# A change to a kernel

A Trainium2 kernel in Tile. Each change is traced through the code before it is run; then its result is given, and at the end why.

## The reference

~~~python
import jax, jax.numpy as jnp
from jax import lax
import numpy as np
D_MODEL = 1024
BATCH = 1
SEQ = 2048
DEPTH = 1
HEAD_DIM = 64
D_MIX = D_MODEL
D_RWKV = D_MIX // 2
D_FOX = D_MIX - D_RWKV
H_RWKV = D_RWKV // HEAD_DIM
H_FOX = D_FOX // HEAD_DIM
DECAY_LORA = 64
AAA_LORA = 64
Q_BLOCK = 128
NORM_EPS = 1e-6
GN_EPS = 64e-5
RW_COLS = 3 * D_RWKV + DECAY_LORA + AAA_LORA
FOX_COLS = 3 * D_FOX + H_FOX
GATE_COLS = D_MIX
D_IN_PROJ = RW_COLS + FOX_COLS + GATE_COLS
kernel_name = "hymba_rwkv7_fox_hybrid"
def rmsnorm(x, g, eps=NORM_EPS):
    xf = x.astype(jnp.float32)
    y = xf * lax.rsqrt(jnp.mean(xf * xf, axis=-1, keepdims=True) + eps)
    return (y * g.astype(jnp.float32)).astype(x.dtype)
def rwkv7_branch(p, mu, w_up, w0, a_up, a0, k_k, k_a, r_k, gn_g, gn_b):
    B, S, _ = p.shape
    dt = p.dtype
    prev = jnp.pad(p, ((0, 0), (1, 0), (0, 0)))[:, :-1]
    p = p + (prev - p) * mu
    r = p[..., 0:D_RWKV]
    k = p[..., D_RWKV:2 * D_RWKV]
    v = p[..., 2 * D_RWKV:3 * D_RWKV]
    wl = p[..., 3 * D_RWKV:3 * D_RWKV + DECAY_LORA]
    al = p[..., 3 * D_RWKV + DECAY_LORA:]
    w = w0 + jnp.tanh(wl) @ w_up
    w = (-jax.nn.softplus(-w) - 0.5).astype(jnp.float32)
    decay = jnp.exp(-jnp.exp(w))
    a = jax.nn.sigmoid(a0 + al @ a_up)
    hs = lambda t: t.reshape(B, S, H_RWKV, HEAD_DIM)
    kk = hs(k * k_k).astype(jnp.float32)
    kk = kk / jnp.maximum(jnp.sqrt(jnp.sum(kk * kk, axis=-1, keepdims=True)), 1e-12)
    k = k * (1.0 + (a - 1.0) * k_a)
    r_h, k_h, v_h, a_h, w_h = hs(r), hs(k), hs(v), hs(a), decay.reshape(B, S, H_RWKV, HEAD_DIM)
    to_time = lambda t: jnp.swapaxes(t.astype(jnp.float32), 0, 1)
    xs = (to_time(r_h), to_time(w_h), to_time(k_h), to_time(v_h), to_time(kk), to_time(a_h))
    def step(state, inp):
        rt, wt, kt, vt, kkt, at = inp
        sa = jnp.einsum('bhvk,bhk->bhv', state, -kkt)
        state = (state * wt[:, :, None, :]
                 + sa[..., :, None] * (kkt * at)[..., None, :]
                 + vt[..., :, None] * kt[..., None, :])
        yt = jnp.einsum('bhvk,bhk->bhv', state, rt)
        return state, yt
    s0 = jnp.zeros((B, H_RWKV, HEAD_DIM, HEAD_DIM), jnp.float32)
    _, y = lax.scan(step, s0, xs)
    y = jnp.swapaxes(y, 0, 1)
    mean = jnp.mean(y, axis=-1, keepdims=True)
    var = jnp.mean(jnp.square(y - mean), axis=-1, keepdims=True)
    y = ((y - mean) * lax.rsqrt(var + GN_EPS)).reshape(B, S, D_RWKV)
    y = y * gn_g.astype(jnp.float32) + gn_b.astype(jnp.float32)
    bonus = jnp.sum((r_h * k_h * r_k).astype(jnp.float32), axis=-1, keepdims=True) * v_h.astype(jnp.float32)
    y = y + bonus.reshape(B, S, D_RWKV)
    return y.astype(dt)
def fox_branch(p, b_f, q_g, k_g):
    B, S, _ = p.shape
    dt = p.dtype
    heads = lambda t: t.reshape(B, S, H_FOX, HEAD_DIM).transpose(0, 2, 1, 3)
    q = rmsnorm(heads(p[..., 0:D_FOX]), q_g)
    k = rmsnorm(heads(p[..., D_FOX:2 * D_FOX]), k_g)
    v = heads(p[..., 2 * D_FOX:3 * D_FOX])
    fl = p[..., 3 * D_FOX:]
    log_f = jax.nn.log_sigmoid((fl + b_f).astype(jnp.float32))
    c = jnp.cumsum(log_f, axis=1).transpose(0, 2, 1)
    scale = HEAD_DIM ** -0.5
    nb = S // Q_BLOCK
    q_blk = q.reshape(B, H_FOX, nb, Q_BLOCK, HEAD_DIM).transpose(2, 0, 1, 3, 4)
    c_blk = c.reshape(B, H_FOX, nb, Q_BLOCK).transpose(2, 0, 1, 3)
    pos = jnp.arange(S, dtype=jnp.int32)
    pos_blk = pos.reshape(nb, Q_BLOCK)
    kf = k.astype(jnp.float32)
    vf = v.astype(jnp.float32)
    def attend(args):
        qb, cb, pb = args
        s = jnp.einsum('bhqd,bhkd->bhqk', qb.astype(jnp.float32), kf) * scale
        s = s + cb[..., :, None] - c[:, :, None, :]
        mask = pos[None, :] <= pb[:, None]
        s = jnp.where(mask[None, None], s, -jnp.inf)
        prob = jax.nn.softmax(s, axis=-1)
        return jnp.einsum('bhqk,bhkd->bhqd', prob, vf).astype(dt)
    o = lax.map(attend, (q_blk, c_blk, pos_blk))
    return o.transpose(1, 0, 3, 2, 4).reshape(B, S, D_FOX)
def setup_inputs(seed: int = 0) -> dict:
    key = jax.random.key(seed)
    ks = jax.random.split(key, 20)
    f32 = jnp.float32
    n = lambda k, shape, s: (jax.random.normal(k, shape, f32) * s)
    L = DEPTH
    return {
        "x": jax.random.normal(ks[0], (BATCH, SEQ, D_MODEL), f32),
        "norm_g": 1.0 + n(ks[1], (L, D_MODEL), 0.02),
        "w_in": n(ks[2], (L, D_MODEL, D_IN_PROJ), D_MODEL ** -0.5),
        "rw_mu": jax.random.uniform(ks[3], (L, RW_COLS), f32, 0.0, 1.0),
        "rw_w_up": n(ks[4], (L, DECAY_LORA, D_RWKV), 0.5 * DECAY_LORA ** -0.5),
        "rw_w0": jax.random.uniform(ks[5], (L, D_RWKV), f32, -5.0, -0.5),
        "rw_a_up": n(ks[6], (L, AAA_LORA, D_RWKV), 0.5 * AAA_LORA ** -0.5),
        "rw_a0": n(ks[7], (L, D_RWKV), 0.1),
        "rw_k_k": 0.85 + n(ks[8], (L, D_RWKV), 0.05),
        "rw_k_a": 1.0 + n(ks[9], (L, D_RWKV), 0.05),
        "rw_r_k": n(ks[10], (L, H_RWKV, HEAD_DIM), 0.1),
        "rw_gn_g": 1.0 + n(ks[11], (L, D_RWKV), 0.02),
        "rw_gn_b": n(ks[12], (L, D_RWKV), 0.01),
        "fox_q_g": 1.0 + n(ks[13], (L, HEAD_DIM), 0.02),
        "fox_k_g": 1.0 + n(ks[14], (L, HEAD_DIM), 0.02),
        "fox_b_f": 3.0 + n(ks[15], (L, H_FOX), 0.5),
        "w_out": n(ks[16], (L, D_MIX, D_MODEL), D_MIX ** -0.5),
        "final_g": 1.0 + n(ks[17], (D_MODEL,), 0.02),
    }
def reference(x, norm_g, w_in, rw_mu, rw_w_up, rw_w0, rw_a_up, rw_a0, rw_k_k, rw_k_a, rw_r_k,
              rw_gn_g, rw_gn_b, fox_q_g, fox_k_g, fox_b_f, w_out, final_g):
    for l in range(DEPTH):
        h = rmsnorm(x, norm_g[l])
        p = h @ w_in[l]
        p_rw = p[..., :RW_COLS]
        p_fox = p[..., RW_COLS:RW_COLS + FOX_COLS]
        gate = p[..., RW_COLS + FOX_COLS:]
        y_rw = rwkv7_branch(p_rw, rw_mu[l], rw_w_up[l], rw_w0[l], rw_a_up[l], rw_a0[l],
                            rw_k_k[l], rw_k_a[l], rw_r_k[l], rw_gn_g[l], rw_gn_b[l])
        y_fox = fox_branch(p_fox, fox_b_f[l], fox_q_g[l], fox_k_g[l])
        y = jnp.concatenate([y_rw, y_fox], axis=-1) * jax.nn.silu(gate)
        x = x + y @ w_out[l]
    return rmsnorm(x, final_g)
_first_inputs = setup_inputs
def setup_inputs(seed=0):
    import zlib
    import numpy as np
    out = dict(_first_inputs(seed))
    spreads = {}
    factors = {'norm_g': 3.089,
     'rw_w_up': 4.879,
     'rw_a0': 3.382,
     'rw_k_k': 3.781,
     'rw_gn_g': 7.181,
     'rw_gn_b': 8.0,
     'fox_q_g': 8.0,
     'fox_k_g': 8.0,
     'fox_b_f': 3.916,
     'final_g': 2.875}
    for name, (base, spread) in spreads.items():
        noise = np.random.default_rng([zlib.crc32(name.encode()), seed]).standard_normal(out[name].shape)
        drawn = base * np.exp(spread * noise) if base else spread * noise
        out[name] = __import__('jax').numpy.asarray(drawn.astype(out[name].dtype))
    for name, factor in factors.items():
        out[name] = (out[name] * factor).astype(out[name].dtype)
    return out
_narrow_inputs = setup_inputs
def setup_inputs(seed=0):
    out = dict(_narrow_inputs(seed))
    wider = {'rw_k_k': 3.98, 'rw_gn_g': 4.44, 'rw_gn_b': 8.22, 'fox_b_f': 6.97, 'final_g': 3.23}
    for name, times in wider.items():
        mean = out[name].mean()
        out[name] = (mean + times * (out[name] - mean)).astype(out[name].dtype)
    return out
_drawn_inputs = setup_inputs
def setup_inputs(seed=0):
    import zlib
    import numpy as np
    out = dict(_drawn_inputs(seed))
    spreads = {}
    factors = {}
    for name, (base, spread) in spreads.items():
        noise = np.random.default_rng([zlib.crc32(name.encode()), seed]).standard_normal(out[name].shape)
        drawn = base * np.exp(spread * noise) if base else spread * noise
        out[name] = __import__('jax').numpy.asarray(drawn.astype(out[name].dtype))
    for name, factor in factors.items():
        out[name] = (out[name] * factor).astype(out[name].dtype)
    return out
~~~

## The kernel

This version passes the check below. Parts that the changes do not touch are left out, as marked.

~~~python
import math
from contextlib import ExitStack
from functools import partial
import concourse.bass as bass
import concourse.tile as tile
from concourse import mybir
from concourse.masks import make_identity
F32 = mybir.dt.float32
F32R = mybir.dt.float32r
F16 = mybir.dt.float16
BF16 = mybir.dt.bfloat16
I32 = mybir.dt.int32
# ... lines 13 to 15 left out
PSUM = bass.MemoryType.PSUM
DRAM = bass.MemoryType.DRAM
S = 2048
DM = 1024
HD = 64
TB = 512
NB = S // TB
KT = DM // 128
# ... lines 24 to 28 left out
LN16 = math.log(16.0)
GS = 32.0
W_AT, F_FROM, F_STEP, I_AT, I_END, F_PRE, F_POST = 2, 0, 1, 1, 2, 0, 0
F_A, F_B = 5, 20
# ... lines 33 to 38 stand in the diff
PH_K, PL_K = 2, 1
VS = 2.0 ** -20
HR = ((0, 64), (64, 128))
def hymba_body(tc, x, norm_g, w_in, rw_mu, rw_w_up, rw_w0, rw_a_up, rw_a0, rw_k_k, rw_k_a, rw_r_k,
               rw_gn_g, rw_gn_b, fox_q_g, fox_k_g, fox_b_f, w_out, final_g, out):
    nc = tc.nc
    def pool(ctx, name, bufs=1, **kw):
        return ctx.enter_context(tc.tile_pool(name=name, bufs=bufs, reuse_waits="tile", **kw))
    ctx = ExitStack()
    with ctx:
        cp = pool(ctx, "const")
        dr = pool(ctx, "dram", space=DRAM)
        def dram(name, shape, dt=F32):
            return dr.tile(shape, dt, name=name)
        d_ga = dram("d_ga", [512, 32, 128])
        d_gl = dram("d_gl", [4, 128, 32, 128])
        d_ar = dram("d_ar", [4, 128, 32, 64])
        d_nk = dram("d_nk", [4, 128, 32, 128])
# ... lines 57 to 64 stand in the diff
        d_gate = dram("d_gate", [1024, S])
        d_nc = dram("d_nc", [8, S])
        d_yf = dram("d_yf", [S, 512])
        def ctile(name, shape, dt=F32):
            return cp.tile(shape, dt, name=name)
        ident = ctile("ident", [128, 128])
        make_identity(nc, ident)
        nhalf = ctile("nhalf", [128, 8])
        nc.vector.memset(nhalf, -0.5)
        def pcol(src, n, name):
            t = ctile(name, [128, n])
            nc.sync.dma_start(t, src.rearrange("o (j p) -> p (o j)", p=128))
# ... lines 77 to 79 left out
        def halves(hi, lo, x):
            nc.scalar.activation(hi, x, AF.Copy)
            nc.gpsimd.tensor_tensor(lo, x, hi.bitcast(F32), ALU.subtract)
# ... lines 83 to 85 left out
        def ts(out_, in_, a, op0, b=None, op1=None, eng=None):
            e = eng or nc.vector
            if b is None:
                e.tensor_scalar(out_, in_, a, None, op0)
            else:
                e.tensor_scalar(out_, in_, a, b, op0, op1)
        def derived(name, src, a, op0, b=None, op1=None):
            t = ctile(name, list(src.shape))
            ts(t, src, a, op0, b, op1)
            return t
        gab_c = ctile("gab_c", [128, 8])
        nc.vector.scalar_tensor_tensor(gab_c, g_c, -1.0, g_c, ALU.mult, ALU.max)
        gam = ctile("gam", [128, 4, 32])
        fl = ctile("fl", [128, 8, 16])
        iscv = ctile("iscv", [128, 8])
        mk = ctile("mk", [128, 128])
        nc.gpsimd.memset(mk, 1.0)
        for r0, r1 in HR:
# ... lines 104 to 106 left out
        eps_gn = ctile("eps_gn", [128, 1])
# ... lines 108 to 112 left out
        ps_f = pool(hctx, "ps_f", B_F, space=PSUM, side="right")
        hT = []
        def load_x_block(b, xp, psx):
            hh = hp.tile([128, KT, TB], F16, name=f"hhi{b}", tag="hhi", bufs=4)
            hl = hp.tile([128, KT, TB], F16, name=f"hlo{b}", tag="hlo", bufs=4)
            x2 = xp.tile([128, 2, DM], F32, name=f"x2{b}", tag="mab" if b == 1 else "z", bufs=2 if b == 1 else 1)
            for j in range(4):
                t0 = b * TB + j * 128
                if j < 2:
                    xt = x2[:, j, :]
                else:
                    xt = xp.tile([128, DM], F32, name=f"xt{b}_{j}", tag=("mu", "tv")[j % 2])
                nc.sync.dma_start(xt, x[0, t0:t0 + 128, :])
# ... lines 126 to 132 left out
                for g in range(2):
                    pt = psx.tile([128, 4, 128], F32, name=f"xp{b}_{j}_{g}", tag="r")
# ... lines 135 to 137 left out
                    gs, js = slice(g * 4, g * 4 + 4), slice(j * 128, j * 128 + 128)
# ... lines 139 to 141 left out
        def pow2_scale(name, mx, n, pl, tag=""):
            e = pl.tile([128, n], I32, name="pe_" + name, tag=f"pe{n}{tag}")
            sc = pl.tile([128, n], F32, name="sc_" + name, tag=f"sc{n}{tag}")
            isc = pl.tile([128, n], F32, name="is_" + name, tag=f"is{n}{tag}", bufs=2)
            ts(e, mx.bitcast(I32), 23, ALU.logical_shift_right)
            ts(e, e, 25, ALU.max)
            ts(sc.bitcast(I32), e, -1, ALU.mult, 268, ALU.add)
            ts(sc.bitcast(I32), sc.bitcast(I32), 23, ALU.logical_shift_left)
            ts(e, e, -24, ALU.add)
            ts(isc.bitcast(I32), e, 23, ALU.logical_shift_left)
            return sc, isc
        def prep_w(n, c0, tag, oh, ol, isc_out):
            wr = wp.tile([128, KT, 128], F32, name="wr_" + n, tag="wr" + tag, bufs=2 if tag == "f" else 1)
            nc.sync.dma_start(wr, w_in[0, :, c0:c0 + 128].rearrange("(k p) n -> p k n", p=128))
            w3 = wr.rearrange("q k (g c) -> q (k g) c", c=64)
            am = wp.tile([128, KT, 2], F32, name="am_" + n, tag="am" + tag)
            amf = am.rearrange("q k g -> q (k g)")
            nc.vector.tensor_reduce(amf, w3, AX.X, ALU.max, apply_absolute_value=True)
            nc.vector.tensor_tensor(am, am, gab_c.unsqueeze(2).to_broadcast([128, KT, 2]), ALU.mult)
# ... lines 161 to 164 left out
            sc, isc = pow2_scale(n, ma, 2, wp, tag)
            nc.vector.tensor_copy(isc_out, isc)
            nc.vector.tensor_tensor(am, g_c.unsqueeze(2).to_broadcast([128, KT, 2]),
                                    sc.unsqueeze(1).to_broadcast([128, KT, 2]), ALU.mult)
            nc.vector.tensor_tensor(w3, w3, amf.unsqueeze(2).to_broadcast([128, 2 * KT, 64]), ALU.mult)
            nc.scalar.activation(oh, wr, AF.Copy)
            nc.gpsimd.tensor_tensor(ol, wr, oh, ALU.subtract)
        def load_tiles(name, offs):
            iall = wp.tile([128, 6], F32, name="ia_" + name, tag="ia", bufs=2)
            ws = []
            for i, c0 in enumerate(offs):
                wh = wp.tile([128, KT, 128], F16, name=f"wh_{name}{i}", tag="wh", bufs=3)
                wl = wp.tile([128, KT, 128], F16, name=f"wl_{name}{i}", tag="wl", bufs=3)
                prep_w(f"{name}{i}", c0, "r", wh, wl, iall[:, 2 * i:2 * i + 2])
                ws.append((wh, wl))
            return ws, iall
        def load_w(name, offs, extra=None):
            wh = wp.tile([128, KT, 386], F16, name="fh_" + name, tag="fh", bufs=2)
            wl = wp.tile([128, KT, 386], F16, name="fl_" + name, tag="fl", bufs=2)
            iall = wp.tile([128, 6], F32, name="ja_" + name, tag="ja", bufs=2)
            for i, c0 in enumerate(offs):
                cs = slice(128 * i, 128 * i + 128)
                prep_w(f"{name}{i}", c0, "f", wh[:, :, cs], wl[:, :, cs], iall[:, 2 * i:2 * i + 2])
            if extra is not None:
                for dst, src in ((wh, extra[0]), (wl, extra[1])):
                    nc.gpsimd.tensor_copy(dst[:, :, 384:386], src)
# ... lines 191 to 196 left out
        def proj_T(name, ps, wh, wl, o, b):
            hh, hl = hT[b]
            n = 0
            for kt in range(KT):
                for a, h in ((wh, hh), (wh, hl), (wl, hh)):
                    nc.tensor.matmul(ps, a[:, kt, o:o + 128], h[:, kt, :], start=n == 0, stop=n == 3 * KT - 1)
                    n += 1
            return ps
# ... lines 205 to 211 stand in the diff
            fm = F("fm", "fm", (128, 8))
            nc.vector.tensor_reduce(fm, wf.rearrange("q k n -> q n k"), AX.X, ALU.max, apply_absolute_value=True)
            fa = F("fa", "fa", (128, 8))
            nc.gpsimd.partition_all_reduce(fa, fm, 128, bass.bass_isa.ReduceOp.max)
            fsc, fisc = pow2_scale("f", fa, 8, fp)
            nc.vector.tensor_tensor(wf, wf, fsc.unsqueeze(1).to_broadcast([128, KT, 8]), ALU.mult)
            wfh = F("wfh", "wfh", (128, KT, 8), F16)
            wfl = F("wfl", "wfl", (128, KT, 8), F16)
# ... lines 220 to 246 stand in the diff
            pc = slice(p * 128, p * 128 + 128)
            wh, wl, isc = w
            nc.vector.tensor_copy(iscv[:, fs], isc[:, 4:6])
            iq = F(f"iq{p}", "iq", (128, 4), bufs=2)
            nc.vector.tensor_copy(iq, isc[:, 0:4])
            i2 = F(f"i2{p}", "i2", (128, 4), bufs=2)
            nc.vector.scalar_tensor_tensor(i2, iq, 1.0 / HD, iq, ALU.mult, ALU.mult)
            for b in range(NB):
                u = f"{p}_{b}"
                t0 = b * TB
                hh, hl = hT[b]
# ... lines 258 to 265 stand in the diff
                    n = 0
                    js = slice(j * 128, j * 128 + 128)
                    for kt in range(KT):
# ... lines 269 to 275 stand in the diff
                    nc.vector.tensor_tensor(st, st, i2, ALU.mult)
                    ts(st, st, 1e-6, ALU.add)
                    rt = F(f"fr{u}_{j}", "fr", (128, 4), bufs=2)
                    nc.gpsimd.tensor_tensor(rt, st, nhalf[:, 0:4], ALU.pow)
                    nc.vector.tensor_tensor(rt, rt, iq, ALU.mult)
                    nc.vector.tensor_tensor(qk, ps[:, 0:256].rearrange("q (a c) -> q a c", a=4),
                                            rt.unsqueeze(2).to_broadcast([128, 4, 64]), ALU.mult)
                    pv = ps[:, 256:384].rearrange("q (a c) -> q a c", a=2)
# ... lines 284 to 293 stand in the diff
                yield
        def gate_proj(n0, nn, w):
            wh, wl, isc = w
            ic = col_scale(f"g{n0}", isc, nn, "f")
            ich = wp.tile([128, nn], F32, name=f"ich{n0}", tag="ich", bufs=2)
            ts(ich, ic, 0.5, ALU.mult)
            for i in range(nn):
# ... lines 301 to 307 stand in the diff
                            nc.scalar.preload_act_table_set("natural_log_exp_and_others")
                    else:
                        nc.scalar.activation(g, ps, AF.Tanh, scale=ich[:, i:i + 1])
# ... lines 311 to 317 stand in the diff
        def group_w(i, fw):
            kind, n = groups[i]
            if kind == "f":
                c, fs = OFF_FOX + n * 128, slice(2 * n, 2 * n + 2)
                return load_w(f"f{n}", [c + j * 512 for j in range(3)], (fw[0][:, :, fs], fw[1][:, :, fs]))
            return load_w(f"g{n}", [OFF_GATE + (n + j) * 128 for j in range(min(3, 8 - n))])
        def fillers():
# ... lines 325 to 327 left out
            for i, (kind, n) in enumerate(groups):
                gen = fox_proj(n, fw, w) if kind == "f" else gate_proj(n, min(3, 8 - n), w)
                next(gen)
# ... lines 331 to 337 stand in the diff
                next(fill, None)
        c1 = ExitStack()
        with c1:
            sp = pool(c1, "p1")
# ... lines 342 to 344 left out
            bonf = sp.tile([128, 128], F32, name="bonf", tag="tm")
# ... lines 346 to 348 left out
            bones = ctile("bones", [128, 128], F32R)
            nc.vector.tensor_copy(bones, bonf)
            cmat = ctile("cmat", [128, 128])
            nc.vector.scalar_tensor_tensor(cmat, bonf, -1.0 / HD, ident, ALU.mult, ALU.add)
            rmask = sp.tile([128, TB], BF16, name="rmask")
            nc.vector.memset(rmask, 1.0)
            nc.vector.memset(rmask.rearrange("p (c t) -> p c t", t=64)[:, :, 0:1], 0.0)
            gbd = sp.tile([128, 4, 2, 128], F32, name="gbd")
            nc.gpsimd.memset(gbd, 0.0)
            carry = sp.tile([128, 13], F32, name="carry")
            nc.vector.memset(carry, 0.0)
            def mix_scales(name, isc, nt, mu, omu):
                ic = col_scale(name, isc, nt, "r")
                a = sp.tile([128, 3], F32, name="sm_" + name, tag="sm", bufs=2)
                b = sp.tile([128, 3], F32, name="so_" + name, tag="so", bufs=2)
# ... lines 364 to 366 left out
            def shifted(name, ps, j, sm, so, o):
                bs = sp.tile([128, TB + 1], F32, name="bs_" + name, tag="bs", bufs=1)
                nc.gpsimd.tensor_copy(bs[:, 0:1], carry[:, j:j + 1])
                nc.scalar.activation(bs[:, 1:TB + 1], ps, AF.Copy, scale=sm)
                nc.gpsimd.tensor_copy(carry[:, j:j + 1], bs[:, TB:TB + 1])
                nc.vector.scalar_tensor_tensor(o, ps, so, bs[:, 0:TB], ALU.mult, ALU.add)
            def T(name, tag, bufs=1, shape=(128, TB), dt=F32):
                return sp.tile(list(shape), dt, name=name, tag=tag, bufs=bufs)
            def c3(t):
                return t.rearrange("q (c t) -> q c t", t=64)
            def low_rank_in(b, ps):
# ... lines 378 to 380 left out
                lw = T(f"lw{b}", "lw", 1, (128, 2, TB), F32R)
                for i, (q0, q1) in enumerate(HR):
                    o0, o1 = HR[1 - i]
                    nc.scalar.activation(lw[q0:q1, i], lt[q0:q1], AF.Copy)
                    nc.gpsimd.tensor_tensor(lw[o0:o1, i], lt[q0:q1], lw[q0:q1, i].bitcast(F32), ALU.subtract)
                nc.sync.dma_start(d_l[b], lw.bitcast(F32))
                return lw
            def low_rank_out(ps, i, lw, pc):
                q0, q1 = HR[i]
                nc.tensor.matmul(ps, uh[:, i, pc], lw[:, i], start=True, stop=False)
                nc.tensor.matmul(ps, ul[q0:q1, pc], lw[q0:q1, i], start=False, stop=True)
            def prep(p, b, r, k, v, lw, mab):
                u = f"{p}_{b}"
                c8 = slice(8 * b, 8 * b + 8)
                pc = slice(p * 128, p * 128 + 128)
                t0 = b * TB
                zw = ps_l.tile([128, TB], F32, name="zw" + u, tag="pl")
                low_rank_out(zw, 0, lw, pc)
# ... lines 399 to 481 left out
                for h in range(2):
                    o0, o1 = HR[1 - h]
                    for par, (q0, q1) in enumerate(HR):
                        nc.scalar.activation(vn[o0:o1, :, par, :], pv[q0:q1, :, h * 64:h * 64 + 64], AF.Copy)
                nc.sync.dma_start(d_vn[p, :, c8, :], vn.rearrange("q c e d -> q (c e) d"))
            def inverse(p, mab):
# ... lines 488 to 495 left out
                tm = T(f"tm{p}", "tm", 1, (128, 256))
                for s_ in range(1, 31):
                    r = 31 - s_
                    w = tm[:, 0:r * s_].rearrange("q (t j) -> q t j", j=s_)
                    nc.vector.tensor_tensor(w, mu[:, s_ + 1:32, s_:s_ + 1].to_broadcast([128, r, s_]),
                                            tv[:, s_:s_ + 1, 0:s_].to_broadcast([128, r, s_]), ALU.mult)
# ... lines 502 to 509 left out
                return partial(inverse_end, p, mab, z, ta)
            def inverse_end(p, mab, z, ta):
                for g in range(2):
                    us = slice(16 * g, 16 * g + 16)
                    pq = ps_r.tile([128, 16, 32], F32, name=f"pQ{p}_{g}", tag="r")
# ... lines 515 to 519 left out
                    qs = T(f"qs{p}_{g}", "tv", 1, (128, 16, 32))
                    pz = ps_r.tile([128, 16, 32], F32, name=f"pZ{p}_{g}", tag="r")
                    for h in range(2):
                        a0 = 64 * h
                        nc.scalar.activation(qs[a0 + 32:a0 + 64], pq[a0 + 32:a0 + 64], AF.Copy)
                        for u in range(16):
                            nc.tensor.matmul(pz[a0:a0 + 32, u, :], qs[a0 + 32:a0 + 64, u, :],
                                             z[a0 + 32:a0 + 64, 16 * g + u, 32:64], start=True, stop=True)
                        nc.scalar.activation(z[a0:a0 + 32, us, 32:64], pz[a0:a0 + 32], AF.Copy)
                nc.sync.dma_start(d_z[p], z)
            load_x_block(0, sp, ps_r)
            whl, wll, iscl = load_w("l", [1536])
            with nc.allow_non_contiguous_dma("small parameter columns"):
                mu_c = pcol(rw_mu, 13, "mu_c")
                w0_c = pcol(rw_w0, 4, "w0_c")
                a0_c = pcol(rw_a0, 4, "a0_c")
                kk_c = pcol(rw_k_k, 4, "kk_c")
                ka_c = pcol(rw_k_a, 4, "ka_c")
# ... lines 538 to 548 stand in the diff
            hw0_c = derived("hw0_c", w0_c, 0.5, ALU.mult)
# ... lines 550 to 558 stand in the diff
                sm, so = mix_scales(f"r{p}", isc, 3, mu_c[:, p:p + 9:4], omu_c[:, p:p + 9:4])
                return ws, sm, so
            rw = [rw_weights(0)]
            step(1)
            uh = sp.tile([128, 2, 512], F32R, name="uh")
            ul = sp.tile([128, 512], F32R, name="ul")
# ... lines 565 to 567 left out
            for i, (q0, q1) in enumerate(HR):
                for o0, o1 in HR:
                    nc.scalar.activation(uh[o0:o1, i], up[q0:q1], AF.Copy)
                nc.gpsimd.tensor_tensor(ul[q0:q1], up[q0:q1], uh[q0:q1, i].bitcast(F32), ALU.subtract)
            for b in range(1, NB):
                load_x_block(b, sp, ps_r)
            mabs = []
            for p in range(4):
                ws, sm, so = rw[p]
                mab = T(f"mab{p}", "mab", 2, (128, 64, 32))
                mabs.append(mab)
                for b in range(NB):
                    if p == 0:
                        ps = proj_T(f"l{b}", ps_mm.tile([128, TB], F32, name=f"pj_l{b}", tag="mm"), whl, wll, 0, b)
                        lw = low_rank_in(b, ps)
                    else:
                        lw = T(f"lw{p}_{b}", "lw", 1, (128, 2, TB), F32R)
                        nc.sync.dma_start(lw.bitcast(F32), d_l[b])
                    if b == W_AT and p < 3:
                        rw.append(rw_weights(p + 1))
                    rkv = []
                    for i in range(3):
                        n = f"r{p}{b}{i}"
                        ps = proj_T(n, ps_mm.tile([128, TB], F32, name="pj_" + n, tag="mm"), *ws[i], 0, b)
                        o = T("sh_" + n, "sh" + "rkv"[i])
                        shifted(n, ps, 4 * i + p, sm[:, i:i + 1], so[:, i:i + 1], o)
                        rkv.append(o)
# ... lines 595 to 606 left out
        def half_seg(hs):
            c2_ = slice(2 * hs, 2 * hs + 2)
# ... lines 609 to 615 left out
            for h, (q0, q1) in enumerate(HR):
                o0, o1 = HR[1 - h]
# ... lines 618 to 625 left out
        def chain(ck, cur, nxt, z, yt):
# ... lines 627 to 629 left out
            last = ck == 31
            if not last:
                tmp = rp.tile([128, 4, 64], F32, name=f"tmp{ck}", tag="tmp")
                for h, (q0, q1) in enumerate(HR):
# ... lines 634 to 648 stand in the diff
            for p in range(4):
                for q0, q1 in HR:
                    nc.tensor.matmul(pu[q0:q1, p, :], z[q0:q1, p, c4, :], xs[q0:q1, p, :], start=True, stop=True)
            nc.vector.tensor_copy(sv_[0:64, cc, :, 0, :], pu[0:64])
# ... lines 653 to 667 stand in the diff
        def group_norm(sg, yt):
            t0 = sg * 256
            bo = rp.tile([128, 4, 256], F32, name=f"bo{sg}", tag="bo", bufs=2)
            gt = rp.tile([128, 4, 256], F32, name=f"gg{sg}", tag="gg", bufs=2)
            nc.sync.dma_start(bo, d_bo[:, t0:t0 + 256].rearrange("(p q) t -> q p t", q=128))
            nc.sync.dma_start(gt, d_gate[0:512, t0:t0 + 256].rearrange("(p q) t -> q p t", q=128))
            for i in range(2):
                p2_ = slice(2 * i, 2 * i + 2)
                sq = rp.tile([128, 2, 256], F32, name=f"ysq{sg}_{i}", tag="ysq")
                sqh = rp.tile([128, 2, 256], F32R, name=f"ysh{sg}_{i}", tag="ysh")
                sql = rp.tile([128, 2, 256], F32R, name=f"ysl{sg}_{i}", tag="ysl")
# ... lines 679 to 681 left out
                pv = ps_c.tile([128, 2, 256], F32, name=f"pvy{sg}_{i}", tag="c")
                head_sum(pv.rearrange("q a t -> q (a t)"), sqh.rearrange("q a t -> q (a t)"),
                         sql.rearrange("q a t -> q (a t)"))
                nc.scalar.activation(sq, pv, AF.Ln, scale=1.0 / HD, bias=eps_gn)
                nc.scalar.activation(sq, sq, AF.Exp, scale=-0.5)
# ... lines 687 to 692 left out
            nc.sync.dma_start(d_yr[:, t0:t0 + 256].rearrange("(p q) t -> q p t", q=128), gt)
        def chain_all():
# ... lines 695 to 704 left out
            hss.append(half_seg(1))
            for h, (q0, q1) in enumerate(HR):
                nc.vector.memset(hss[0][3][q0:q1, 0, :, h, :], 0.0)
            for sg in range(8):
                yt = rp.tile([128, 4, 256], F32, name=f"yt{sg}", tag="yt", bufs=2)
                for c in range(4):
# ... lines 711 to 713 left out
                    if c % 2 == 0:
                        with tc.high_priority(offset=L_PRI):
                            if ck // 2 + 2 < 16:
                                hss.append(half_seg(ck // 2 + 2))
                            if c and sg < 7:
                                zs.append(z_load(sg + 1))
# ... lines 720 to 726 left out
        with c2:
# ... lines 728 to 736 left out
            nc.vector.tensor_copy(identb, ident)
# ... lines 738 to 754 left out
            def decay_setup(p):
                hs = slice(2 * p, 2 * p + 2)
# ... lines 757 to 759 left out
                nc.vector.tensor_tensor(zf, fl[:, hs], bf_b[:, hs].unsqueeze(2).to_broadcast([128, 2, 16]), ALU.add)
                nc.vector.scalar_tensor_tensor(u_, zf, -1.0, zf, ALU.mult, ALU.max)
                nc.scalar.activation(u_, u_, AF.Exp, scale=-1.0)
                ts(y_, u_, 1.0, ALU.add)
                ts(w_, y_, -1.0, ALU.add)
                nc.vector.tensor_tensor(u_, u_, w_, ALU.subtract)
# ... lines 766 to 769 left out
                ts(zf, zf, 0.0, ALU.min)
                nc.vector.tensor_tensor(zf, zf, u_, ALU.subtract)
# ... lines 772 to 778 left out
                nc.vector.tensor_tensor(y_, y_, u_, ALU.subtract)
                nc.vector.tensor_tensor(f(w_), p1[:, 0, :], f(y_), ALU.add)
                nc.vector.tensor_copy(c_[:, hs], w_)
                nc.vector.tensor_copy(cref[:, hs].rearrange("q h (a b) -> q h a b", b=4),
                                      y_.rearrange("q h (a b) -> q h a b", b=4)[:, :, :, 0:1]
                                      .to_broadcast([128, 2, 4, 4]))
                p3 = ps_q.tile([32, 128], F32, name=f"cumT{p}", tag="q")
                nc.tensor.transpose(p3, f(w_), ident)
                nct = A(f"nct{p}", "nct", (32, 128))
                ts(nct, p3, -1.0, ALU.mult)
                nc.sync.dma_start(d_nc[hs].rearrange("h (j q) -> (h j) q", q=128), nct)
            def v_setup(h):
                vi = ap_.tile([128, 1], F32, name=f"vi{h}", tag="vi", bufs=2)
                ts(vi, iscv[:, h:h + 1], 1.0 / VS, ALU.mult)
                vh = ap_.tile([128, 16, 66], F16, name=f"va{h}", tag="va", bufs=2)
                vl = ap_.tile([128, 16, 64], F16, name=f"vb{h}", tag="vb", bufs=2)
                nc.sync.dma_start(vh, d_v[0][h // 2, :, h % 2])
                nc.sync.dma_start(vl, d_v[1][h // 2, :, h % 2])
                return vh, vl, vi
# ... lines 798 to 808 stand in the diff
                nc.vector.memset(mx, -3e38)
                for i in range(16):
                    nb = i // 4 + 1
                    cut = [round((i + 1) * 128 * b / nb / 32) * 32 for b in range(nb + 1)]
                    for b in range(nb):
                        sq_n[0] += 1
                        psp = sq_more[0] if sq_more and sq_n[0] % 3 == 0 else ps_q
                        ps = psp.tile([128, 512], F32, name=f"sq{h}_{i}_{b}", tag="q")
                        last = b == nb - 1
                        ks = slice(cut[b], cut[b + 1])
                        w = cut[b + 1] - cut[b]
                        nc.tensor.matmul(ps[:, :w], qa[:, i * 128:i * 128 + 128], ka[:, ks],
# ... lines 821 to 823 left out
                        jk = ap_.tile([128, 512], BF16, name=f"jk{h}_{i}_{b}", tag="jk")
# ... lines 825 to 831 left out
                nc.tensor.transpose(pg, gm, ident)
                gh = ap_.tile([16, 128], F16, name=f"gh{h}", tag="gh", bufs=2)
                gl = ap_.tile([16, 128], F16, name=f"gl{h}", tag="gl", bufs=2)
                nc.vector.tensor_copy(gh, pg)
                nc.vector.tensor_tensor(gl, pg, gh, ALU.subtract)
                return qa, ka, gh, gl
# ... lines 838 to 846 stand in the diff
                return qa, ka, qb, kb, *v_setup(h)
            def head_out(h, qa, ka, qb, kb, vh, vl, vi, blocks=range(4)):
                for qb_ in blocks:
                    nj = 4 * qb_ + 4
                    q0 = qb_ * 512
                    u = f"{h}_{qb_}"
                    be = ap_.tile([128, 16], F32, name="be" + u, tag="be", bufs=2)
                    nc.vector.tensor_scalar(be[:, :nj], c_[:, h, :nj], cref[:, h, 4 * qb_:4 * qb_ + 1], -1.0,
                                            ALU.subtract, ALU.mult)
                    pv = ps_v.tile([128, 4, 66], F32, name="pv" + u, tag="v")
                    for j in range(nj):
                        o = max(j - 4 * qb_, 0)
                        c0 = 128 * o
                        ps = ps_s.tile([128, 512], F32, name=f"st{u}_{j}", tag="s")
                        diag = j >= 4 * qb_
                        k0 = j * 128
                        nc.tensor.matmul(ps[:, c0:], ka[:, k0:k0 + 128], qa[:, q0 + c0:q0 + 512], start=True, stop=False)
                        nc.tensor.matmul(ps[:, c0:], kb[0:66, k0:k0 + 128], qb[0:66, q0 + c0:q0 + 512],
# ... lines 865 to 867 left out
                        p32 = ap_.tile([128, 512], F32, name=f"p32{u}_{j}", tag="p32", bufs=PB)
                        ph = ap_.tile([128, 512], F16, name=f"ph{u}_{j}", tag="ph", bufs=PB2)
                        pl = ap_.tile([128, 512], F16, name=f"pl{u}_{j}", tag="pl", bufs=PB2)
# ... lines 871 to 873 left out
                        else:
                            nc.scalar.activation(ph[:, c0:], p32[:, c0:], AF.Copy)
                        eng = nc.vector if j % PL_M == PL_K else nc.gpsimd
                        eng.tensor_tensor(pl[:, c0:], p32[:, c0:], ph[:, c0:], ALU.subtract)
                        for qq in range(o, 4):
                            s_ = slice(qq * 128, qq * 128 + 128)
# ... lines 880 to 889 left out
                    ts(rc, rc, vi, ALU.mult)
                    nc.vector.tensor_tensor(ot, pv[:, :, 0:64], rc.unsqueeze(2).to_broadcast([128, 4, 64]), ALU.mult)
# ... lines 892 to 924 left out
            with c3_:
# ... lines 926 to 939 left out
                def out_tile(i):
                    t0 = i * 128
# ... lines 942 to 949 left out
                    pt = ps_x.tile([128, 4, 128], F32, name=f"pt{i}", tag="x")
# ... lines 951 to 982 left out
def kernel(**inputs):
# ... lines 984 to 990 left out
    for name in _INS:
        a = _np.ascontiguousarray(inputs[name])
        arrays[f"in_{name}_dram"] = a
        args.append(nc.dram_tensor(f"in_{name}_dram", a.shape, _mybir.dt.from_np(a.dtype), kind="ExternalInput").ap())
    for i, (shape, dtype) in enumerate(_OUTS):
        dt = _mybir.dt.from_np(_np.dtype(dtype))
        args.append(nc.dram_tensor(f"out_{i}_dram", shape, dt, kind="ExternalOutput").ap())
# ... lines 998 to 1002 left out
~~~

## The check

Each version is built for the chip and then run in the instruction-level simulator with its race detector on. The run must end, and the outputs must be finite and agree with the reference within bounds. A version can fail by a data race, a semaphore race, a deadlock, NaN or inf, wrong values, a read of memory that it has not written, or a refusal by the build. The simulator fills memory that was never written with NaN and refuses most reads of bytes that still belong to an earlier tile. Tile gives a tile its slot at its first write; tiles of one tag take their slots in the order in which the code first writes them, while other ready work may be reordered; a deadlock over slots is found when the kernel is built. The race detector takes semaphore waits and drains, with what follows from them, as order. Queue order serves between TensorE's matmuls and transposes, except in the row-tile case below; on another engine it does not order a compute instruction's write after an earlier compute instruction's read, whatever the distance. It also counts as data races, when nothing orders them, two engines on one PSUM bank and 32-partition quadrant, reads included; two matmuls from different row tiles of one tiling mode into one bank and quadrant; and two Pool instructions in which different Q7 cores both read or both write the same 16 partitions, the cores being counted from each operand's start partition. A wait on an engine's compute instruction covers its earlier compute instructions. Most reads of SBUF or PSUM bytes last written under another tensor's name are refused, padding included.

## Change 1, to the kernel above

~~~diff
--- before.py
+++ after.py
@@ -33,6 +33,7 @@
 A_1, A_2 = 2, 1
 VB, PB, PB2 = 2, 3, 3
 H_I = 2
+G_B, Q_B, T_B = 1, 2, 2
 C_PRI, H_B, L_PRI, G_1 = 0, 4, 0, 2
 B_MM, B_L, B_R, B_F = 2, 1, 2, 3
 PH_M, PL_M = 3, 3
@@ -57,8 +58,7 @@
         d_vn = dram("d_vn", [4, 128, 32, 64])
         d_z = dram("d_z", [4, 128, 32, 64])
         d_bo = dram("d_bo", [512, S])
-        d_q = [dram(f"d_q{i}", [512, S], F16) for i in range(2)]
-        d_k = [dram(f"d_k{i}", [512, S], F16) for i in range(2)]
+        d_qk = dram("d_qk", [S, 8 * 320 + 64], F16)
         d_v = [dram(f"d_v{i}", [4, 128, 2, 16, 66 - 2 * i], F16) for i in range(2)]
         d_l = dram("d_l", [NB, 128, 2, TB])
         d_yr = dram("d_yr", [512, S])
@@ -205,7 +205,7 @@
         def F(name, tag, shape, dt=F32, bufs=1):
             return fp.tile(list(shape), dt, name=name, tag=tag, bufs=bufs)
         def forget_w():
-            wf = F("wf", "qk", (128, KT, 8), bufs=3)
+            wf = F("wf", "qk", (128, KT, 8), bufs=Q_B)
             with nc.allow_non_contiguous_dma("eight columns"):
                 nc.sync.dma_start(wf, w_in[0, :, OFF_F:OFF_F + 8].rearrange("(k p) n -> p k n", p=128))
             nc.vector.tensor_tensor(wf, wf, g_c.unsqueeze(2).to_broadcast([128, KT, 8]), ALU.mult)
@@ -220,27 +220,6 @@
             nc.vector.tensor_copy(wfh, wf)
             nc.vector.tensor_tensor(wfl, wf, wfh, ALU.subtract)
             return wfh, wfl, fisc
-        late = []
-        def behind():
-            while late:
-                late.pop(0)()
-        def fox_turn(p, b, j0, qkn, qkt):
-            u = f"{p}_{b}_{j0}"
-            pt = ps_f.tile([128, 2, 2, 128], F32, name="pt" + u, tag="f")
-            for j in range(2):
-                for i in range(2):
-                    nc.tensor.transpose(pt[:, i, j, :], qkn[j][:, 2 * i:2 * i + 2, :].rearrange("q a c -> q (a c)"),
-                                        ident)
-            js = slice(j0 * 128, j0 * 128 + 256)
-            for i, sc in ((0, 1.0), (1, gk_c)):
-                src = pt[:, i].rearrange("q a c -> q (a c)")
-                nc.scalar.activation(qkt[i][:, 0, js], src, AF.Copy, scale=sc)
-                nc.vector.scalar_tensor_tensor(qkt[i][:, 1, js], src, sc, qkt[i][:, 0, js], ALU.mult, ALU.subtract)
-            if j0:
-                pc = slice(p * 128, p * 128 + 128)
-                for i, d in ((0, d_q), (1, d_k)):
-                    for a in range(2):
-                        nc.sync.dma_start(d[a][pc, b * TB:b * TB + TB], qkt[i][:, a])
         def fox_proj(p, fw, w):
             fisc = fw[2]
             fs = slice(2 * p, 2 * p + 2)
@@ -258,8 +237,6 @@
                 vh = F("vh" + u, "vh", (128, 2, 4, 66), F16)
                 vl = F("vl" + u, "vl", (128, 2, 4, 64), F16)
                 nc.gpsimd.memset(vh[:, :, :, 64:66], 1.0)
-                qkt = [F(f"qkt{u}_{i}", f"qt{i}", (128, 2, TB), F16) for i in range(2)]
-                qkn = []
                 for j in range(4):
                     tt = b * 4 + j
                     ps = ps_f.tile([128, 386], F32, name=f"pf{u}_{j}", tag="f")
@@ -269,7 +246,7 @@
                         for a, w in ((hh, wh), (hh, wl), (hl, wh)):
                             nc.tensor.matmul(ps, a[:, kt, js], w[:, kt, :], start=n == 0, stop=n == 3 * KT - 1)
                             n += 1
-                    qk = F(f"qk{u}_{j}", "qk", (128, 4, 64), bufs=3)
+                    qk = F(f"qk{u}_{j}", "qk", (128, 4, 64), bufs=Q_B)
                     nc.scalar.activation(qk.rearrange("q a c -> q (a c)"), ps[:, 0:256], AF.Square)
                     st = F(f"ft{u}_{j}", "ft", (128, 4), bufs=2)
                     nc.vector.tensor_reduce(st, qk, AX.X, ALU.add)
@@ -284,10 +261,15 @@
                     nc.scalar.activation(vh[:, :, j, 0:64], pv, AF.Copy, scale=VS)
                     nc.vector.scalar_tensor_tensor(vl[:, :, j], pv, VS, vh[:, :, j, 0:64], ALU.mult, ALU.subtract)
                     nc.vector.tensor_tensor(fl[:, fs, tt], ps[:, 384:386], fisc[:, fs], ALU.mult)
-                    qkn.append(qk)
-                    behind()
-                    if j % 2:
-                        late.append(partial(fox_turn, p, b, j - 1, qkn[j - 1:j + 1], qkt))
+                    nc.gpsimd.tensor_tensor(qk[:, 2:4], qk[:, 2:4], gk_r.unsqueeze(1).to_broadcast([128, 2, 64]),
+                                            ALU.mult)
+                    qs = F(f"qs{u}_{j}", "qt1", (128, 2, 5, 64), F16, bufs=T_B)
+                    nc.scalar.activation(qs[:, :, 0], qk[:, 0:2], AF.Copy)
+                    nc.scalar.activation(qs[:, :, 2:4], qk[:, 2:4].unsqueeze(2).to_broadcast([128, 2, 2, 64]), AF.Copy)
+                    nc.vector.tensor_tensor(qs[:, :, 1], qk[:, 0:2], qs[:, :, 0], ALU.subtract)
+                    nc.vector.tensor_tensor(qs[:, :, 4], qk[:, 2:4], qs[:, :, 2], ALU.subtract)
+                    nc.sync.dma_start(d_qk[t0 + j * 128:t0 + j * 128 + 128, p * 640:p * 640 + 640],
+                                      qs.rearrange("q h i c -> q (h i c)"))
                 for i, t in ((0, vh), (1, vl)):
                     nc.sync.dma_start(d_v[i][p, :, :, 4 * b:4 * b + 4].rearrange("q a j c -> q a (j c)"),
                                       t.rearrange("q a j c -> q a (j c)"))
@@ -301,7 +283,7 @@
                 for b in range(NB):
                     u = f"{n0 + i}_{b}"
                     ps = proj_T(f"g{u}", ps_f.tile([128, TB], F32, name=f"pj_g{u}", tag="f"), wh, wl, i * 128, b)
-                    g = F("gv" + u, f"qt{b % 2}", (128, TB))
+                    g = F("gv" + u, "qt0", (128, TB), bufs=G_B)
                     if n0 + i == 7 and b == NB - 1:
                         with tc.tile_critical():
                             nc.scalar.activation(g, ps, AF.Tanh, scale=ich[:, i:i + 1])
@@ -311,7 +293,6 @@
                     nc.vector.scalar_tensor_tensor(g, g, 1.0, ps, ALU.add, ALU.mult)
                     nc.scalar.activation(g, g, AF.Copy, scale=ic[:, i:i + 1])
                     nc.sync.dma_start(d_gate[(n0 + i) * 128:(n0 + i) * 128 + 128, b * TB:b * TB + TB], g)
-                    behind()
                     if b % 2:
                         yield
         groups = [("f", 0), ("f", 1), ("f", 2), ("g", 0), ("g", 3), ("g", 6), ("f", 3)]
@@ -331,7 +312,6 @@
                 yield
                 w = group_w(i + 1, fw) if i + 1 < len(groups) else None
                 yield from gen
-            behind()
         fill = fillers()
         def step(n):
             for _ in range(n):
@@ -538,11 +518,10 @@
                 rk_c = pcol(rw_r_k.rearrange("o h d -> o (h d)"), 4, "rk_c")
                 gng_c = pcol(rw_gn_g, 4, "gng_c")
                 gnb_c = pcol(rw_gn_b, 4, "gnb_c")
-                qg_c = ctile("qg_c", [128, 1])
-                kg_c = ctile("kg_c", [128, 1])
-                for q0, q1 in HR:
-                    nc.sync.dma_start(qg_c[q0:q1], fox_q_g.rearrange("o p -> p o"))
-                    nc.sync.dma_start(kg_c[q0:q1], fox_k_g.rearrange("o p -> p o"))
+            gk_r = ctile("gk_r", [128, 64])
+            nc.sync.dma_start(gk_r, fox_q_g.to_broadcast([128, 64]))
+            kg_r = sp.tile([128, 64], F32, name="kg_r", tag="tm")
+            nc.sync.dma_start(kg_r, fox_k_g.to_broadcast([128, 64]))
             bf_b = ctile("bf_b", [128, 8])
             nc.sync.dma_start(bf_b, fox_b_f.to_broadcast([128, 8]))
             omu_c = derived("omu_c", mu_c, -1.0, ALU.mult, 1.0, ALU.add)
@@ -550,9 +529,7 @@
             ha0_c = derived("ha0_c", a0_c, 0.5, ALU.mult)
             hka_c = derived("hka_c", ka_c, 0.5, ALU.mult)
             oka_c = derived("oka_c", ka_c, -0.5, ALU.mult, 1.0, ALU.add)
-            gk_c = ctile("gk_c", [128, 1])
-            nc.vector.tensor_tensor(gk_c, qg_c, kg_c, ALU.mult)
-            ts(gk_c, gk_c, 0.125, ALU.mult)
+            nc.vector.scalar_tensor_tensor(gk_r, gk_r, 0.125, kg_r, ALU.mult, ALU.mult)
             sml, sol = mix_scales("l", iscl, 1, mu_c[:, 12:13], omu_c[:, 12:13])
             def rw_weights(p):
                 ws, isc = load_tiles(f"r{p}", [i * 512 + p * 128 for i in range(3)])
@@ -634,15 +611,15 @@
                     nc.gpsimd.tensor_tensor(tmp[q0:q1], sv_[q0:q1, cc, :, h, :],
                                             gam[q0:q1, :, ck].unsqueeze(2).to_broadcast([64, 4, 64]), ALU.mult)
             px = ps_c.tile([128, 4, 64], F32, name=f"pX{ck}", tag="c")
-            for p in range(4):
-                for h, (q0, q1) in enumerate(HR):
+            for h, (q0, q1) in enumerate(HR):
+                for p in range(4):
                     nc.tensor.matmul(px[q0:q1, p, :], g_[:, p, h, cc, 0:64], sv_[:, cc, p, h, :],
                                      start=True, stop=True)
             xs = rp.tile([128, 4, 64], F32, name=f"xs{ck}", tag="xs")
             nc.vector.tensor_copy(xs, px)
             py = ps_y.tile([128, 4, 64], F32, name=f"pY{ck}", tag="y")
-            for p in range(4):
-                for h, (q0, q1) in enumerate(HR):
+            for h, (q0, q1) in enumerate(HR):
+                for p in range(4):
                     nc.tensor.matmul(py[q0:q1, p, :], sv_[:, cc, p, h, :], g_[:, p, h, cc, 64:128],
                                      start=p == 0, stop=False, skip_group_check=True)
             pu = ps_c.tile([128, 4, 64], F32, name=f"pU{ck}", tag="c")
@@ -653,15 +630,15 @@
             nc.scalar.activation(sv_[64:128, cc, :, 1, :], pu[64:128], AF.Copy)
             if not last:
                 pn = ps_c.tile([128, 4, 64], F32, name=f"pS{ck}", tag="c")
-                for p in range(4):
-                    for h, (q0, q1) in enumerate(HR):
+                for h, (q0, q1) in enumerate(HR):
+                    for p in range(4):
                         nc.tensor.matmul(pn[q0:q1, p, :], nk_[:, p, cc, h, :], sv_[:, cc, p, h, :],
                                          start=True, stop=True)
                 dst, dc = (sv_, 1) if cc == 0 else (nxt[3], 0)
                 for h, (q0, q1) in enumerate(HR):
                     nc.vector.tensor_tensor(dst[q0:q1, dc, :, h, :], pn[q0:q1], tmp[q0:q1], ALU.add)
-            for p in range(4):
-                for h, (q0, q1) in enumerate(HR):
+            for h, (q0, q1) in enumerate(HR):
+                for p in range(4):
                     nc.tensor.matmul(py[q0:q1, p, :], sv_[q0:q1, cc, p, h, :], ar_[q0:q1, p, cc, :],
                                      start=False, stop=p == 3, skip_group_check=True)
             nc.scalar.activation(yt[:, :, c4 * 64:c4 * 64 + 64], py, AF.Copy)
@@ -798,11 +775,9 @@
             def head_max(h):
                 qa = ap_.tile([128, S], F16, name=f"qa{h}", tag="qa", bufs=3)
                 ka = ap_.tile([128, S], F16, name=f"ka{h}", tag="ka", bufs=3)
-                r = slice(h * 64, h * 64 + 64)
-                nc.sync.dma_start(qa[0:64], d_q[0][r])
-                nc.sync.dma_start(qa[64:128], d_q[1][r])
-                nc.sync.dma_start(ka[0:64], d_k[0][r])
-                nc.sync.dma_start(ka[64:128], d_k[0][r])
+                c = h * 320
+                nc.sync.dma_start(qa, d_qk[:, c:c + 128], transpose=True)
+                nc.sync.dma_start(ka, d_qk[:, c + 128:c + 256], transpose=True)
                 ncb = ap_.tile([128, S], F32, name=f"ncb{h}", tag="ncb")
                 nc.sync.dma_start(ncb, d_nc[h:h + 1, :].to_broadcast([128, S]))
                 mx = ap_.tile([128, 16, 4], F32, name=f"mx{h}", tag="mx", bufs=2)
@@ -838,9 +813,9 @@
             def head_loads(h, qa, ka, gh, gl):
                 qb = ap_.tile([128, S], F16, name=f"qb{h}", tag="qb", bufs=2)
                 kb = ap_.tile([128, S], F16, name=f"kb{h}", tag="kb", bufs=2)
-                r = slice(h * 64, h * 64 + 64)
-                nc.sync.dma_start(qb[0:64], d_q[0][r])
-                nc.sync.dma_start(kb[0:64], d_k[1][r])
+                c = h * 320 + 256
+                nc.sync.dma_start(qb[0:64], qa[0:64])
+                nc.sync.dma_start(kb, d_qk[:, c:c + 128], transpose=True)
                 nc.gpsimd.memset(kb[64:66], GS)
                 nc.sync.dma_start(qb[64:65].rearrange("o (j q) -> o j q", q=128), gh)
                 nc.sync.dma_start(qb[65:66].rearrange("o (j q) -> o j q", q=128), gl)
~~~

### Trace

1. Hunks in diff order.
   - `G_B, Q_B, T_B = 1, 2, 2` adds constants.
   - `d_q`, `d_k` give way to one DRAM tile `d_qk`, [2048, 8*320+64] = [2048, 2624] F16.
   - `wf` and `qk`: tag "qk" goes from 3 to 2 slots.
   - `behind`, `late` and `fox_turn` (PE transposes in `ps_f`, `qkt` tiles, four stores) are removed.
   - `fox_proj` gains a Pool multiply by `gk_r`, a tile `qs` (tag "qt1", 2 slots), two ACT copies, two DVE subtracts and one store.
   - `gate_proj`: `g` sits on "qt0" only, with 1 slot.
   - Setup: `gk_r` [128,64] const; `kg_r` in `sp` under tag "tm".
   - `chain`: four matmul loops go from p-outer to h-outer (`px`, `py`, `pn`, `py` again).
   - `head_max`, `head_loads`: DMA transposes from `d_qk`; `qb[0:64]` is copied from `qa[0:64]`.

2. Space. Tag "qk": `wf` is 8*8*4 = 256 B and `qk` is 4*64*4 = 1024 B, so 2 slots drop from 3072 to 2048. "qt0" and "qt1" were 2048 each; now 2048 and 2*2*5*64*2 = 2560. The total of these three tags falls from 7168 to 6656 B. `gk_r` is 256 B in place of three small columns. Growth is negligible.

3. Do the values of `gk_r` match the old scale? The old `gk_c` was q_g*k_g*0.125 on the partition holding d, after a transpose. The new line `scalar_tensor_tensor(gk_r, gk_r, 0.125, kg_r, ALU.mult, ALU.mult)` gives the same product along the free axis, and `gk_r.unsqueeze(1).to_broadcast([128, 2, 64])` meets `qk[:, 2:4]`, the two k heads (offsets run q, k, v, 128 columns each). It is an SBUF-only Pool operation. `gk_r` is completed before `step(1)`, the first printed call of the filler. The values match.

4. Tag "tm": `bonf` is written first and last read by `cmat`; `kg_r` is next, read once by the `gk_r` product; `tm{p}` follows in `inverse`. Each predecessor's readers stand earlier in the code, so one slot is enough.

5. `qs` contents. Slot 0 is q high, slot 1 is qk minus slot 0, slots 2:4 are k high twice, slot 4 is k minus slot 2. Five slots of 64 for two heads are 640 values, all written before the store. The store goes to columns p*640 to p*640+640: p=0 gives 0:640, p=1 gives 640:1280, p=3 gives 1920:2560. Rows are t0+j*128: b=0,j=0 gives 0:128; b=3,j=3 gives 1920:2048. So the writes cover [0:2048, 0:2560] exactly.

6. Does the 1-slot `g` jam against the critical block? For n0+i=7, b=3, the slot's last owner is b=2. Its readers and its store to `d_gate` are traced before the critical block, which holds only the Tanh and the table preload. The release needs nothing from inside the block. With `behind()` gone, no later transpose holds "qk" slots either: each `qk` dies in its own trip, at the subtract into slot 4. No cycle.

7. The `chain` reorder. For `py`, `start=p == 0` clears the bank on the quadrants written. The Trainium skill's PSUM page says the cleared region is the bank times the quadrants the matmul writes. With h=0, p=0 the quadrants are 0 and 1; p=1..3 then find their columns' bits clear and overwrite. With h=1, p=0 quadrants 2 and 3 are cleared, leaving h=0's bits alone. The closing loop uses row tiles `sv_[q0:q1]` with outputs on the same q0:q1, so the two row tiles write different quadrants. Per half, the p order and accumulation are unchanged. `px` and `pn` start on every matmul with nothing to add. The order is sound.

8. Are the transposes legal? Source [2048,128] F16 in DRAM, destination [128,2048] SBUF, issued from `nc.sync`. The skill's DMA page demands 2-byte dtype, HWDGE, SBUF destination and a partition count in multiples of 16; all hold. All printed transposes come from one issuing engine, and Tile serializes transposes between streams.

9. Head layout. For h=0, `qa` takes 0:128 (q high, q low) and `ka` takes 128:256 (k high twice), as the old four loads gave. For h=7, c=2240: `qa` 2240:2368, `ka` 2368:2496. All are written. `qb[0:64]` from `qa[0:64]` is q high, equal to the old `d_q[0]`.

10. `kb` for each head reads c = h*320+256 through c+128. For h=0 that is 256:384: k low in 256:320 and head 1's q high in 320:384. For h=3 it is 1216:1344: the extra half is head 4's q high, stored by p=2. For h=7 it is 2496:2624. Question: who writes 2560:2624? Step 5 ends the stores at 2560. `d_qk` is a name new with this diff, so no unchanged hidden line can write it. Nothing writes those 64 columns over all 2048 rows; they are the +64 padding.

11. Does that reach a result? The transpose puts these bytes in kb[64:128] of head 7. `nc.gpsimd.memset(kb[64:66], GS)` and the `kb[0:66, ...]` operand keep rows 66:128 out of the matmul. The product would therefore be right; the memset follows the transpose as a write after a write that Tile tracks. But the DMA itself reads 2048*64 unwritten F16 values, NaN in the simulator, and the check lists a read of unwritten memory as a failure. Harmless use downstream does not write the source.

12. Order of `d_qk` writes and reads is carried by Tile's dependencies on one DRAM tile; head 5's extra half needs p=3's store. The hidden scheduling of the last filler group cannot be settled here.

13. Weighing: arithmetic, slots, PSUM order and transpose legality close. The remaining fault is certain on every schedule: head 7's `kb` transpose reads 2560:2624 of `d_qk`, which no line writes. The uncertainty is whether the simulator objects to a DMA moving unwritten DRAM bytes whose copies are never consumed. The forecast is a refusal of that read.

Verdict before the run: it reads memory that it has not written, or goes out of bounds (chance of passing: 38 in 100).

### Result

The version produced NaN or inf.

~~~text
NonfiniteError: d_qk_67 has 131072 nan elements, 50%
~~~

## Trying a fix

Steps 10 and 11 found it. The 131072 NaN elements of `d_qk_67` are 2048 rows times the 64 unwritten columns 2560:2624, half of the 2048 by 128 view that head 7's `kb` transpose reads. The repair tried here writes that padding before the transpose.

~~~diff
--- before.py
+++ after.py
@@ -271,4 +271,6 @@
                     nc.sync.dma_start(d_qk[t0 + j * 128:t0 + j * 128 + 128, p * 640:p * 640 + 640],
                                       qs.rearrange("q h i c -> q (h i c)"))
+                    if p == 0:
+                        nc.sync.dma_start(d_qk[t0 + j * 128:t0 + j * 128 + 128, 2560:2624], qs[:, 1, 0])
                 for i, t in ((0, vh), (1, vl)):
                     nc.sync.dma_start(d_v[i][p, :, :, 4 * b:4 * b + 4].rearrange("q a j c -> q a (j c)"),
~~~

The 16 trips of `p == 0` each store 128 rows, so all 2048 rows of columns 2560:2624 hold finite F16 values. They reach only `kb[64:128]` of head 7, where the memset or the 66-row operand keeps them out. No tile is added; `qs` merely has a second reader before its slot is freed. The remaining risk is a race or a wrong value behind the aborted read, less likely since only the view with the padding was reported. Chance of passing: 80 in 100.

The patched version passed the check.

The run confirms that with the padding written the check passes; the patched version was not run on a chip. The patch removes the unwritten source that the message reports and keeps the whole change. It costs 16 extra stores of values that nothing uses, so by the code it changes no output and only quiets the check. By the code (not run), one fill of the padding ahead of the transposes would also do. The forecast's "`qs` merely has a second reader" is false: the two subtracts read `qs` slots 0 and 2 as well, so what is added is a second store.

## Why change 1 failed

The deciding rule comes from the check and the message: a DMA source that holds NaN fails, whether or not the copies are used later. Before the change `kb[0:64]` was loaded from exactly the 64 rows `d_k[1][r]`, so no load went past its field.

On a chip (not run) the stray bytes would land in `kb[64:128]`. Rows 64:66 are overwritten by `memset(kb[64:66], GS)`, and the printed matmul takes `kb[0:66, ...]`. By the code, only the checker objects.

The trace in hindsight. The forecast was right on the cause; its last words were not. Steps 10 and 11 decided it.

Step 13 misses the form in "a refusal of that read": the run reported a `NonfiniteError` for NaN elements. Its doubt, whether the simulator objects to a DMA moving bytes that are never consumed, is settled: it does.

Step 12 leaves the hidden scheduling of the last filler group open. The patched version adds its stores at `p == 0`, not in that group, and passes.

To carry over. When packed fields in a DRAM tile are fetched by fixed-width transposes wider than the field needed, compute the last head's end column and compare it with the last stored column. Under this check, unwritten padding in a DMA source fails even if no later operand uses it.
